# A change to a kernel

A Trainium2 kernel in raw Bass. Each change is traced through the code before it is run; then its result is given, and at the end why.

## The inputs

From the reference program:

~~~python
D_MODEL = 1024
BATCH = 1
SEQ = 512
DEPTH = 1
N_META = 16
CHUNK = 64
PAD = CHUNK - N_META
M_HEADS = 4
R_HEADS = 4
HEAD_DIM = D_MODEL // (M_HEADS + R_HEADS)
M_WIDTH = M_HEADS * HEAD_DIM
R_WIDTH = R_HEADS * HEAD_DIM
MIX_WIDTH = M_WIDTH + R_WIDTH
PROJ_WIDTH = 4 * M_WIDTH + 4 * R_WIDTH + 2 * M_HEADS
PEER_HEADS = 8
PEER_KEYS = 128
PEER_EXPERTS = PEER_KEYS * PEER_KEYS
PEER_TOPK = 16
PEER_QDIM = 256
PEER_TOKEN_BLOCK = 256
ROPE_BASE = 10000.0
EPS = 1e-6
kernel_name = "hymba_mlstm_retnet_peer_block"
F32 = jnp.float32
_drawn_inputs = setup_inputs
def setup_inputs(seed: int = 0) -> dict:
    key = jax.random.key(seed)
    ks = jax.random.split(key, 16)
    nrm = jax.random.normal
    x = nrm(ks[0], (BATCH, SEQ, D_MODEL), F32)
    meta_tokens = nrm(ks[1], (N_META, D_MODEL), F32)
    norm1_w = 1.0 + 0.01 * nrm(ks[2], (DEPTH, D_MODEL), F32)
    w_in = nrm(ks[3], (DEPTH, D_MODEL, PROJ_WIDTH), F32) * D_MODEL ** -0.5
    i_bias = 0.1 * nrm(ks[4], (DEPTH, M_HEADS), F32)
    f_bias = jnp.linspace(3.0, 6.0, M_HEADS, dtype=F32)[None, :] + 0.01 * nrm(ks[5], (DEPTH, M_HEADS), F32)
    gate_bias = jnp.concatenate([i_bias, f_bias], axis=-1)
    m_norm_w = 1.0 + 0.01 * nrm(ks[6], (DEPTH, M_WIDTH), F32)
    r_norm_w = 1.0 + 0.01 * nrm(ks[7], (DEPTH, R_WIDTH), F32)
    w_out = nrm(ks[8], (DEPTH, MIX_WIDTH, D_MODEL), F32) * MIX_WIDTH ** -0.5
    norm2_w = 1.0 + 0.01 * nrm(ks[9], (DEPTH, D_MODEL), F32)
    peer_w_query = nrm(ks[10], (DEPTH, D_MODEL, PEER_HEADS * PEER_QDIM), F32) * D_MODEL ** -0.5
    peer_sub_keys = nrm(ks[11], (DEPTH, 2, PEER_KEYS, PEER_QDIM // 2), F32) * (PEER_QDIM // 2) ** -0.5
    peer_w_down = nrm(ks[12], (DEPTH, PEER_EXPERTS, D_MODEL), F32) * D_MODEL ** -0.5
    peer_w_up = nrm(ks[13], (DEPTH, PEER_EXPERTS, D_MODEL), F32) * PEER_HEADS ** -0.5
    final_norm_w = 1.0 + 0.01 * nrm(ks[14], (D_MODEL,), F32)
    return {"x": x, "meta_tokens": meta_tokens, "norm1_w": norm1_w, "w_in": w_in,
            "gate_bias": gate_bias, "m_norm_w": m_norm_w, "r_norm_w": r_norm_w, "w_out": w_out,
            "norm2_w": norm2_w, "peer_w_query": peer_w_query, "peer_sub_keys": peer_sub_keys,
            "peer_w_down": peer_w_down, "peer_w_up": peer_w_up, "final_norm_w": final_norm_w}
def setup_inputs(seed=0):
    import zlib
    import numpy as np
    out = dict(_drawn_inputs(seed))
    spreads = {}
    factors = {'m_norm_w': 23.843, 'r_norm_w': 41.726, 'norm2_w': 21.29, 'final_norm_w': 33.123}
    for name, (base, spread) in spreads.items():
        noise = np.random.default_rng([zlib.crc32(name.encode()), seed]).standard_normal(out[name].shape)
        drawn = base * np.exp(spread * noise) if base else spread * noise
        out[name] = __import__('jax').numpy.asarray(drawn.astype(out[name].dtype))
    for name, factor in factors.items():
        out[name] = (out[name] * factor).astype(out[name].dtype)
    return out
~~~

## The kernel

This version passes the check below. Parts that the changes do not touch are left out, as marked.

~~~python
import math
from contextlib import ExitStack
import concourse.bass as bass
from concourse import mybir
F32 = mybir.dt.float32
F32R = mybir.dt.float32r
F16 = mybir.dt.float16
U32 = mybir.dt.uint32
ALU = mybir.AluOpType
ACT = mybir.ActivationFunctionType
AX = mybir.AxisListType
P = 128
D = 1024
KD = D // P
SEQ = 512
META = 16
TOK = SEQ + META
TT = SEQ // P
MH, RH = 4, 4
NH = MH + RH
PH = 8
TOPK = 16
EPS = 1e-6
SCALE = P ** -0.5
GSCALE = 4096.0
B_OUT = 4 * NH
B_OUT2 = B_OUT + 4
B_QUERY = B_OUT + KD
B_DOWN = B_QUERY + 2 * PH
B_UP = B_DOWN + P
B_END = B_UP + P
RING = 4
LEAD = 2
PRE = 4
PLAIN = 12
BUILD = 16
POST = P - PRE - TT * (PLAIN + BUILD)
PIECES = 16
BATCH = 4
PER_TILE = P // BATCH // BUILD
FIRST = 272
REST = TOK - FIRST
F_ROW = 32
G_ROWS = F_ROW + MH
KT = TT + 1
ROWS = [P] * TT + [TOK - TT * P]
T0 = [max(0, j * P - META) for j in range(KT)]
COLS = [SEQ - t0 for t0 in T0]
S_AT = [sum(COLS[:j]) for j in range(KT + 1)]
S_BANK = [(3, 0), (4, 0), (6, 0), (6, COLS[2]), (4, COLS[1])]
XS = slice(META, TOK)
NORM_OF = [0, 1, TT, 2, 3] + list(range(TT))
NORM_ROWS = [META if t == TT else P for t in NORM_OF]
NORM_COLS = [slice(0, META) if t == TT else slice(META + t * P, META + (t + 1) * P) for t in NORM_OF]
T_COS, T_SIN, T_DEC = 0, TOK, 2 * TOK
T_SWAP = T_DEC + RH * TOK
T_ONE = T_SWAP + P
T_MEAN = T_ONE + P
T_SEL = T_MEAN + P
T_END = T_SEL + MH * P
def mixer_peer_kernel(nc, x, meta, w_blocks, w_gates, gate_bias, gains, final_gain, keys, ident_in, table_in, out):
    a_dram = nc.dram_tensor("act_scratch", (P, P, SEQ), F32, kind="Internal").ap()
    g_dram = nc.dram_tensor("gate_scratch", (P, P, SEQ), F32, kind="Internal").ap()
    ctx = ExitStack()
    with ctx:
        def sb(name, shape, dt=F32, scope=ctx):
            return scope.enter_context(nc.sbuf_tensor(name, shape, dt))
        def sem(name):
            return ctx.enter_context(nc.semaphore(name))
# ... lines 70 to 77 left out
        gain = sb("gain", [P, 2 * KD + NH])
        sums = sb("sums", [P, 16])
        rstd = sb("rstd", [P, 16])
        fence_cell = sb("fence_cell", [P, 5])
        with ExitStack() as region:
            xn = sb("xn", [P, 2, D], scope=region)
            ntmp = sb("ntmp", [P, 2, KD, P], scope=region)
            junk = sb("junk", [P, D], scope=region)
            mt = sb("mt", [META, D], scope=region)
        with ExitStack() as region:
            topv = sb("topv", [P, TT, 2, PH, TOPK], scope=region)
            topi = sb("topi", [P, TT, 2, PH, TOPK], scope=region)
            cand = sb("cand", [P, PH, TOPK * TOPK], scope=region)
            tv = sb("tv", [P, PH, TOPK], scope=region)
            ti = sb("ti", [P, PH * TOPK], U32, scope=region)
            tj = sb("tj", [P, 2, PH * TOPK], U32, scope=region)
            tf = sb("tf", [P, 2, PH * TOPK], scope=region)
            dist = sb("dist", [P, PH, TOPK], scope=region)
            expd = sb("expd", [P, PH, TOPK], scope=region)
# ... lines 97 to 103 left out
        y_l = sb("y_l", [P, KD, SEQ], F32R)
        with ExitStack() as region:
            table = sb("table", [P, T_END], scope=region)
            qT = sb("qT", [P, 2, SEQ], scope=region)
            kT = sb("kT", [P, 2, TOK], scope=region)
            vT = sb("vT", [P, TOK], scope=region)
            v_tok = sb("v_tok", [P, 2, TT * P], scope=region)
            v_last = sb("v_last", [ROWS[TT], 2, P], scope=region)
            og = sb("og", [P, 2, SEQ], scope=region)
            eg = sb("eg", [P, SEQ], scope=region)
            decay = sb("decay", [P, max(S_AT[KT], 3 * TOK)], scope=region)
            probs = sb("probs", [P, max(S_AT[KT], 3 * TOK)], scope=region)
            floor = sb("floor", [P, SEQ], scope=region)
            hden = sb("hden", [P, SEQ], scope=region)
            hx = sb("hx", [P, SEQ], scope=region)
            hxc = sb("hxc", [P, SEQ], scope=region)
            hsq = sb("hsq", [P, SEQ], scope=region)
            hy = sb("hy", [P, SEQ], scope=region)
            q_raw = sb("q_raw", [P, SEQ], scope=region)
            k_raw = sb("k_raw", [P, TOK], scope=region)
            rot = sb("rot", [P, TOK], scope=region)
            gm = sb("gm", [MH, 2, TOK], scope=region)
            u_col = sb("u_col", [P, TT + 1, MH], scope=region)
            wg = sb("wg", [P, KD * G_ROWS], scope=region)
            wg_h = sb("wg_h", [P, KD * G_ROWS], F32R, scope=region)
            wg_l = sb("wg_l", [P, KD * G_ROWS], F32R, scope=region)
            gb = sb("gb", [G_ROWS, 1], scope=region)
        with ExitStack() as region:
            qx = sb("qx", [P, 2, SEQ], scope=region)
            sc = sb("sc", [P, 2, TT, P], scope=region)
            t8v = sb("t8v", [P, TT, 2, TOPK], scope=region)
            t8i = sb("t8i", [P, TT, 2, TOPK], U32, scope=region)
            sc_rest = sb("sc_rest", [P, 2, TT, P], scope=region)
            xn2 = sb("xn2", [P, 2, D], scope=region)
            ntmp2 = sb("ntmp2", [P, 2, KD, P], scope=region)
            junk_n2 = sb("junk_n2", [P, D], scope=region)
# ... lines 140 to 152 left out
        ps = ctx.enter_context(nc.psum_tensor("ps", [P, 8, 512], F32))
        w_loaded = [sem(f"w_loaded{i}") for i in range(RING)]
        w_hi, w_lo, w_used = sem("w_hi"), sem("w_lo"), sem("w_used")
        x_loaded = [sem(f"x_loaded{i}") for i in range(TT + 1)]
        c_loaded, wg_loaded = sem("c_loaded"), sem("wg_loaded")
        t_loaded = sem("t_loaded")
        nt_r, nt_xn, nt_tr, nt_f, nt_hi, nt_lo = (sem(n) for n in ("nt_r", "nt_xn", "nt_tr", "nt_f", "nt_hi", "nt_lo"))
        act_own, dve_own = sem("act_own"), sem("dve_own")
        wg_split_h, wg_split = sem("wg_split_h"), sem("wg_split")
        g_mm, g_an, g_ln, g_u, g_ut, g_ready = (sem(n) for n in ("g_mm", "g_an", "g_ln", "g_u", "g_ut", "g_ready"))
        pj_ev, s_done, p_done, den_done, pv_done, den_abs = (
            sem(n) for n in ("pj_ev", "s_done", "p_done", "den_done", "pv_done", "den_abs"))
        x_ready, mean_done, xc_ready, sq_ready, var_done, rstd_done = (sem(n) for n in ("x_ready", "mean_done", "xc_ready", "sq_ready", "var_done", "rstd_done"))
        y_ready, y_hi, y_lo, o_exp = (sem(n) for n in ("y_ready", "y_hi", "y_lo", "o_exp"))
        vt_done, vt_ev, bc_done, d_done, masked, sw_done, rope_done = (sem(n) for n in ("vt_done", "vt_ev", "bc_done", "d_done", "masked", "sw_done", "rope_done"))
        rows_done, mix_added = sem("rows_done"), sem("mix_added")
        qx_ready, sc_done, sc_ev, sc_used = (sem(n) for n in ("qx_ready", "sc_done", "sc_ev", "sc_used"))
        iota_ready = sem("iota_ready")
        chunk_free, dist_ready, exp_ready, route_ready, route_tr, oh_ready, gm_done, g_ev = (
# ... lines 172 to 177 left out
        block = ctx.enter_context(nc.Block())
        def table_cols(at, n, rows=P):
            return table[0:rows, at:at + n]
        def norm_bank(n):
            return 2 * (n % 2) if n <= TT else 2 * (n - TT - 1)
        @block.sync
        def _(sp):
            def known(v):
                return v if isinstance(v, int) else sp.snap(v)
# ... lines 187 to 198 left out
            for t in range(TT):
# ... lines 200 to 203 left out
                if t == 1:
                    sp.dma_start(mt[:, :], meta).then_inc(x_loaded[TT], 16)
                    sp.dma_start(wg[:, :], w_gates).then_inc(wg_loaded, 16)
                    sp.dma_start(gb[:, :], gate_bias).then_inc(wg_loaded, 16)
            for u in range(RING):
                load_weights(0, u)
            sp.dma_start(table[:, :], table_in).then_inc(t_loaded, 16)
            sp.dma_start(keys_t[:, :, :], keys).then_inc(t_loaded, 16)
            with sp.Fori(1, (B_DOWN + PRE) // RING) as q:
                for u in range(RING):
                    load_weights(q, u)
            def store_act(q, u):
                n = known(q * RING + u)
                ready = known(q * RING + (u + 1))
                sp.wait_ge(a_ready, ready)
                if isinstance(q, int):
                    dst = a_dram[n, :, :]
                else:
                    dst = a_dram[bass.ds(n, 1), :, :].rearrange("o p t -> p (o t)")
                sp.dma_start(dst, a_out[:, u % 2, :]).then_inc(a_stored[u % 2], 16)
            g_view = g_dram.rearrange("j p t -> p j t")
            def store_chunk(r, piece):
                js = slice(piece * P // PIECES, (piece + 1) * P // PIECES)
                if piece == 0:
                    sp.wait_ge(g_ev, known(r * (P // BATCH) + P // BATCH))
                cols = slice(r * P, (r + 1) * P) if isinstance(r, int) else bass.ds(known(r * P), P)
                sp.dma_start(g_view[:, js, cols], gchunk[:, js, :]).then_inc(chunk_free, 16)
            def down_unit(q, chunk=None, i=0, tiles=PLAIN):
                for u in range(RING):
                    b_unit = q + (B_DOWN // RING + (u + 6) // RING)
                    load_weights(b_unit, (u + 6) % RING)
                    if chunk is not None:
                        tile = i * RING + u
                        for piece in range(tile * PIECES // tiles, (tile + 1) * PIECES // tiles):
                            store_chunk(chunk, piece)
                    store_act(q, u)
# ... lines 240 to 243 left out
            with sp.Fori(1, TT) as r:
# ... lines 245 to 247 left out
                with sp.Fori(0, BUILD // RING) as i:
                    down_unit(at + i + PLAIN // RING)
            def load_ag(q, u, first=False):
                n = known(q * RING + u)
                free = known(q * RING + (u - RING + 1))
# ... lines 253 to 271 left out
            sp.dma_start(fgain[:, :], final_gain).then_inc(f_loaded, 16)
            def up_unit(q, weights=True):
                for u in range(RING):
                    if weights or u < RING - 6 % RING:
                        load_weights(q + (B_UP // RING + (u + 6) // RING), (u + 6) % RING)
                    load_ag(q + 1, u)
# ... lines 278 to 285 left out
        def _(pool):
            def split_low(q, u):
                pool.wait_ge(w_hi, q * RING + (u + 1))
                nc.gpsimd.tensor_tensor(w_l[:, u, :], raw[:, u, :], w_h[:, u, :].bitcast(F32), ALU.subtract).then_inc(w_lo, 1)
            for n in range(TT):
                cols = NORM_COLS[n]
                pool.wait_ge(nt_hi, n + 1)
                nc.gpsimd.tensor_tensor(xt_l[:, :, cols], ntmp[:, n % 2, :, 0:NORM_ROWS[n]], xt_h[:, :, cols].bitcast(F32),
                                        ALU.subtract).then_inc(nt_lo, 1)
            for b in range(LEAD):
                split_low(0, b)
            for h in range(NH + 1):
                for s in range(4):
                    if h < NH:
                        b = 4 * h + s + LEAD
                        split_low(b // RING, b % RING)
                    if s == 0 and 1 <= h <= MH:
                        pool.wait_ge(d_done, h)
                        for j in range(KT):
                            late = META if j == 0 else 0
                            blk = decay[0:ROWS[j], S_AT[j]:S_AT[j] + ROWS[j] - late]
# ... lines 307 to 309 left out
            for b in range(B_OUT + LEAD, B_QUERY):
                split_low(b // RING, b % RING)
            pool.wait_ge(y_lo, NH)
            nc.gpsimd.iota(iota16[:, :], [[1, P]], base=0, channel_multiplier=0,
                           allow_small_or_imprecise_dtypes=True).then_inc(iota_ready, 1)
            with pool.Fori(B_QUERY // RING, B_DOWN // RING) as q:
                for u in range(RING):
# ... lines 317 to 321 left out
        def _(act):
            own = [0]
            def link(ins):
                own[0] += 1
                ins.then_inc(act_own, 1)
                act.wait_ge(act_own, own[0])
            def split_high(q, u, first=False):
                act.wait_ge(w_loaded[u], q * 16 + 16)
                if not first:
                    act.wait_ge(w_used, q * RING + (u - RING + 1))
                nc.scalar.copy(w_h[:, u, :], raw[:, u, :]).then_inc(w_hi, 1)
            def high(b):
                split_high(b // RING, b % RING, first=b < RING)
            def inv_rms(src, n, scratch, ready, rows=P):
                link(nc.scalar.activation(scratch, src, ACT.Square, accum_out=sums[0:rows, n:n + 1]))
                link(nc.scalar.activation(sums[0:rows, n:n + 1], sums[0:rows, n:n + 1], ACT.Ln, bias=EPS, scale=1.0 / D))
                nc.scalar.activation(rstd[0:rows, n:n + 1], sums[0:rows, n:n + 1], ACT.Exp, scale=-0.5).then_inc(ready, 1)
            def high_xt(n):
                tmp = ntmp if n <= TT else ntmp2
                act.wait_ge(nt_f, n + 1)
                nc.scalar.copy(xt_h[:, :, NORM_COLS[n]], tmp[:, n % 2, :, 0:NORM_ROWS[n]]).then_inc(nt_hi, 1)
            nc.scalar.preload_act_table_set("natural_log_exp_and_others")
            for n in range(TT + 1):
# ... lines 345 to 348 left out
                if t == TT:
                    act.wait_ge(wg_loaded, 32)
                    nc.scalar.copy(wg_h[:, :], wg[:, :]).then_inc(wg_split_h, 1)
                if n >= 2:
                    high_xt(n - 2)
            high_xt(TT - 1)
            high_xt(TT)
            high(0)
            high(1)
            act.wait_ge(g_an, 1)
            link(nc.scalar.activation(hxc[0:MH, :], hx[0:MH, :], ACT.Exp))
            link(nc.scalar.activation(hxc[0:MH, 0:SEQ], hxc[0:MH, 0:SEQ], ACT.Ln, bias=1.0))
            act.wait_ge(g_an, 2)
            link(nc.scalar.activation(rot[0:MH, 0:META], rot[0:MH, 0:META], ACT.Exp))
            nc.scalar.activation(rot[0:MH, 0:META], rot[0:MH, 0:META], ACT.Ln, bias=1.0).then_inc(g_ln, 1)
            for h in range(NH + 1):
                is_m = h < MH
                pair = h % 2
                if h < NH:
                    high(4 * h + LEAD)
                if h >= 1:
                    g = h - 1
                    act.wait_ge(vt_done, g + 1)
                    if g >= 2:
                        act.wait_ge(pv_done, g - 1)
                    nc.scalar.copy(v_tok[:, g % 2, :], ps[:, 7, :])
                    nc.scalar.copy(v_last[:, g % 2, :], ps[0:ROWS[TT], 4, 0:P]).then_inc(vt_ev, 1)
                    if g < MH:
                        act.wait_ge(bc_done, g + 1)
                        act.wait_ge(g_ready, 1)
                        if g >= 1:
                            act.wait_ge(p_done, g)
                            act.wait_ge(x_ready, g)
                        for j in range(KT):
                            nc.scalar.activation(decay[0:ROWS[j], S_AT[j]:S_AT[j + 1]], ps[0:ROWS[j], 5, T0[j]:SEQ], ACT.Exp,
                                                 bias=u_col[0:ROWS[j], j, g:g + 1], scale=-1.0)
                        nc.scalar.activation(floor[:, :], ps[:, 6, :], ACT.Exp, scale=-1.0).then_inc(d_done, 1)
                    if g >= 1:
                        act.wait_ge(y_ready, g)
                        nc.scalar.copy(y_h[:, g - 1, :], hy[:, :]).then_inc(y_hi, 1)
                if h < NH:
                    act.wait_ge(w_used, 4 * h + 1)
                    if is_m:
                        if h >= 2:
                            act.wait_ge(s_done, h - 1)
                        nc.scalar.copy(qT[:, pair, :], ps[:, 0, :]).then_inc(pj_ev, 1)
                    else:
                        if h > MH:
                            act.wait_ge(rope_done, h - MH)
                        nc.scalar.copy(q_raw[:, :], ps[:, 0, :]).then_inc(pj_ev, 1)
                    high(4 * h + 1 + LEAD)
                    act.wait_ge(w_used, 4 * h + 2)
                    dst = kT[:, pair, :] if is_m else k_raw[:, :]
                    nc.scalar.copy(dst[:, 0:FIRST], ps[:, 1, 0:FIRST])
                    nc.scalar.copy(dst[:, FIRST:TOK], ps[:, 2, 0:REST]).then_inc(pj_ev, 1)
                if h >= 1:
                    g = h - 1
                    if g < MH:
                        act.wait_ge(den_done, g + 1)
                        nc.scalar.activation(hden[:, :], ps[:, 3, :], ACT.Abs).then_inc(den_abs, 1)
                    else:
                        act.wait_ge(pv_done, g + 1)
                        nc.scalar.copy(hx[:, :], ps[:, 7, :]).then_inc(x_ready, 1)
                if h < NH:
                    high(4 * h + 2 + LEAD)
                    act.wait_ge(w_used, 4 * h + 3)
                    nc.scalar.copy(vT[:, 0:FIRST], ps[:, 0, 0:FIRST])
                    nc.scalar.copy(vT[:, FIRST:TOK], ps[:, 2, REST:2 * REST]).then_inc(pj_ev, 1)
                if h >= 1:
                    act.wait_ge(xc_ready, h)
                    nc.scalar.activation(hsq[:, :], hxc[:, :], ACT.Square).then_inc(sq_ready, 1)
                if h < NH:
                    high(4 * h + 3 + LEAD)
                if h == NH - 1:
                    high(B_OUT + LEAD)
                if h < NH:
                    act.wait_ge(w_used, 4 * h + 4)
                    if h >= 2:
                        act.wait_ge(y_ready, h - 1)
                    if is_m:
                        nc.scalar.activation(og[:, pair, :], ps[:, 1, :], ACT.Exp, scale=-1.0).then_inc(pj_ev, 1)
                    else:
                        nc.scalar.copy(og[:, pair, :], ps[:, 1, :]).then_inc(pj_ev, 1)
                        act.wait_ge(pj_ev, 4 * h + 4)
                        nc.scalar.activation(eg[:, :], og[:, pair, :], ACT.Exp, scale=-1.0).then_inc(o_exp, 1)
                if h == NH - 1:
                    high(B_OUT + LEAD + 1)
                if h >= 1:
                    act.wait_ge(var_done, h)
                    link(nc.scalar.activation(hsq[:, :], ps[:, 3, :], ACT.Ln, bias=EPS))
                    nc.scalar.activation(hsq[:, :], hsq[:, :], ACT.Exp, scale=-0.5).then_inc(rstd_done, 1)
            act.wait_ge(y_ready, NH)
            nc.scalar.copy(y_h[:, NH - 1, :], hy[:, :]).then_inc(y_hi, 1)
            for b in range(B_OUT2, B_QUERY):
                high(b)
# ... lines 444 to 452 left out
            high_xt(2 * TT)
            def query(i, first=False):
                for p in range(2):
                    act.wait_ge(w_used, i * 2 + (B_QUERY + p + 1))
                    if not first:
                        act.wait_ge(sc_done, i * 2 + (p - 1))
                    nc.scalar.copy(qx[:, p, :], ps[:, p, :]).then_inc(qx_ready, 1)
                for p in range(2):
                    act.wait_ge(sc_done, i * 2 + (p + 1))
                    if not first:
                        act.wait_ge(sc_used, i * 2 + (p - 1))
                    nc.scalar.copy(sc[:, p, :, :], ps[:, 2 + p, :].rearrange("p (t n) -> p t n", t=TT)).then_inc(sc_ev, 1)
            for i in range(2):
                high(B_QUERY + 2 * i + LEAD)
                high(B_QUERY + 2 * i + 1 + LEAD)
                query(i, first=i == 0)
            with act.Fori(1, PH // 2) as i2:
                for half in range(2):
                    for p in range(2):
                        split_high(i2 + (B_QUERY // RING + half), (2 * half + p + LEAD) % RING)
                    query(i2 * 2 + half)
            def gelu(q, u, first=False):
                act.wait_ge(w_used, q * RING + (B_DOWN + u + 1))
                if not first:
                    act.wait_ge(a_stored[u % 2], q * 32 + 16 * (u // 2))
                nc.scalar.activation(a_out[:, u % 2, :], ps[:, u % 2, :], ACT.Gelu).then_inc(a_ready, 1)
            def down_tile(q, u, first=False):
                split_high(q + (B_DOWN // RING + (u + LEAD) // RING), (u + LEAD) % RING)
                gelu(q, u, first)
# ... lines 482 to 504 left out
            def high_ga(q, u, first=False):
                act.wait_ge(ga_done, q * RING + (u + 1))
                if not first:
                    act.wait_ge(w_used, q * RING + (B_UP + u - RING + 1))
                nc.scalar.copy(y_h[:, u, :], ga[:, u % 2, :]).then_inc(ga_hi, 1)
# ... lines 510 to 513 left out
            def up_tile(q, u):
                split_high(q + (B_UP // RING + (u + LEAD) // RING), (u + LEAD) % RING)
                high_ga(q + (u + LEAD) // RING, (u + LEAD) % RING, first=isinstance(q, int) and q == 0 and u < LEAD)
# ... lines 517 to 528 left out
        def _(dve):
            own = [0]
            def link(ins):
                own[0] += 1
                ins.then_inc(dve_own, 1)
                dve.wait_ge(dve_own, own[0])
            def scale_rows(n):
                t, rows = NORM_OF[n], NORM_ROWS[n]
                src = acc[:, t, :] if t < TT else mt[:, :]
                dve.wait_ge(nt_r, n + 1)
                if n >= 2:
                    dve.wait_ge(nt_tr, n - 1)
                nc.vector.tensor_scalar((xn if n <= TT else xn2)[0:rows, n % 2, :], src, rstd[0:rows, n:n + 1], None, ALU.mult).then_inc(nt_xn, 1)
            def apply_gain(n):
                width = NORM_ROWS[n]
                g0 = 0 if n <= TT else KD
                dve.wait_ge(nt_tr, n + 1)
                if n >= 2:
                    dve.wait_ge(nt_lo, n - 1)
                bank = norm_bank(n)
                src = ps[:, bank:bank + 2, :].rearrange("p b (k c) -> p (b k) c", c=P)
                nc.vector.tensor_tensor((ntmp if n <= TT else ntmp2)[:, n % 2, :, 0:width], src[:, :, 0:width],
                                        gain[:, g0:g0 + KD].unsqueeze(2).broadcast_to([P, KD, width]),
                                        ALU.mult).then_inc(nt_f, 1)
            def low_xt(n):
                cols = NORM_COLS[n]
                tmp = ntmp if n <= TT else ntmp2
                dve.wait_ge(nt_hi, n + 1)
                nc.vector.tensor_tensor(xt_l[:, :, cols], tmp[:, n % 2, :, :], xt_h[:, :, cols].bitcast(F32),
                                        ALU.subtract).then_inc(nt_lo, 1)
            dve.wait_ge(c_loaded, 32)
            for n in range(TT + 1):
                scale_rows(n)
                if NORM_OF[n] == TT:
                    dve.wait_ge(wg_split_h, 1)
                    nc.vector.tensor_tensor(wg_l[:, :], wg[:, :], wg_h[:, :].bitcast(F32), ALU.subtract).then_inc(wg_split, 1)
                if n >= 1:
                    apply_gain(n - 1)
            apply_gain(TT)
            dve.wait_ge(nt_lo, TT)
            low_xt(TT)
            gi, gf, gl = (probs[0:MH, k * TOK:(k + 1) * TOK] for k in range(3))
            gs, gu, g1 = (decay[0:MH, k * TOK:(k + 1) * TOK] for k in range(3))
            dve.wait_ge(g_mm, 1)
            dve.wait_ge(wg_loaded, 32)
            for gate, row in ((gi, 0), (gf, F_ROW)):
                rows = slice(row, row + MH)
                for dst, bank in ((slice(0, FIRST), 4), (slice(FIRST, TOK), 5)):
                    last = nc.vector.tensor_scalar(gate[:, dst], ps[rows, bank, 0:dst.stop - dst.start], gb[rows, :], None, ALU.add)
            link(last)
            nc.vector.scalar_tensor_tensor(hx[0:MH, :], gf[:, META:TOK], -1.0, gf[:, META:TOK], ALU.mult, ALU.min).then_inc(g_an, 1)
            nc.vector.scalar_tensor_tensor(rot[0:MH, 0:META], gf[:, 0:META], -1.0, gf[:, 0:META], ALU.mult, ALU.min).then_inc(g_an, 1)
            link(nc.vector.memset(g1, 1.0))
            dve.wait_ge(g_ln, 1)
            link(nc.vector.scalar_tensor_tensor(gl[:, META:TOK], gf[:, META:TOK], 0.0, hxc[0:MH, :], ALU.min, ALU.subtract))
            link(nc.vector.scalar_tensor_tensor(gl[:, 0:META], gf[:, 0:META], 0.0, rot[0:MH, 0:META], ALU.min, ALU.subtract))
            link(nc.vector.tensor_tensor_scan(gs, g1, gl, 0.0, ALU.mult, ALU.add))
            link(nc.vector.tensor_tensor(gu, gi, gs, ALU.subtract))
            link(nc.vector.tensor_tensor_scan(gm[:, 0, :], g1, gu, 0.0, ALU.mult, ALU.max))
            nc.vector.tensor_tensor(gm[:, 1, :], gm[:, 0, :], gs, ALU.add).then_inc(g_u, 1)
            dve.wait_ge(g_ut, 1)
            nc.vector.tensor_copy(u_col[:, 0:TT, :], ps[:, 3, 0:TT * MH].rearrange("p (t h) -> p t h", h=MH))
            nc.vector.tensor_copy(u_col[0:ROWS[TT], TT, :], ps[0:ROWS[TT], 3, TT * MH:(TT + 1) * MH]).then_inc(g_ready, 1)
            dve.wait_ge(t_loaded, 32)
            for h in range(NH + 1):
                if h >= 1:
                    g = h - 1
                    gp = g % 2
                    if g >= MH:
                        dve.wait_ge(sw_done, g - MH + 1)
                        if g >= 2:
                            dve.wait_ge(s_done, g - 1)
# ... lines 601 to 606 left out
                        link(nc.vector.tensor_tensor(kT[:, gp, :], k_raw[:, :], cos, ALU.mult))
                        nc.vector.tensor_tensor(kT[:, gp, :], kT[:, gp, :], rot[:, :], ALU.add).then_inc(rope_done, 1)
                    if g >= MH:
                        dve.wait_ge(o_exp, g - MH + 1)
# ... lines 611 to 613 left out
                    if g >= 1:
                        dve.wait_ge(y_hi, g)
                        nc.vector.tensor_tensor(y_l[:, g - 1, :], hy[:, :], y_h[:, g - 1, :].bitcast(F32), ALU.subtract).then_inc(y_lo, 1)
                    dve.wait_ge(s_done, g + 1)
                    if g < MH:
# ... lines 619 to 630 left out
                    last.then_inc(p_done, 1)
                    if g < MH:
                        dve.wait_ge(den_abs, g + 1)
                        link(nc.vector.tensor_tensor(hden[:, :], hden[:, :], floor[:, :], ALU.max))
                        dve.wait_ge(pj_ev, 4 * g + 4)
                        link(nc.vector.scalar_tensor_tensor(hden[:, :], og[:, gp, :], 1.0, hden[:, :], ALU.add, ALU.mult))
                        link(nc.vector.reciprocal(hden[:, :], hden[:, :]))
                        dve.wait_ge(pv_done, g + 1)
                        nc.vector.tensor_tensor(hx[:, :], ps[:, 7, :], hden[:, :], ALU.mult).then_inc(x_ready, 1)
                    dve.wait_ge(mean_done, g + 1)
                    nc.vector.tensor_tensor(hxc[:, :], hx[:, :], ps[:, 4, :], ALU.subtract).then_inc(xc_ready, 1)
                    dve.wait_ge(rstd_done, g + 1)
                    head_gain = gain[:, 2 * KD + g:2 * KD + g + 1]
                    if g < MH:
                        nc.vector.scalar_tensor_tensor(hy[:, :], hxc[:, :], head_gain, hsq[:, :], ALU.mult, ALU.mult).then_inc(y_ready, 1)
                    else:
                        link(nc.vector.scalar_tensor_tensor(hxc[:, :], hxc[:, :], head_gain, hsq[:, :], ALU.mult, ALU.mult))
                        nc.vector.tensor_tensor(hy[:, :], hxc[:, :], og[:, gp, :], ALU.mult).then_inc(y_ready, 1)
            dve.wait_ge(y_hi, NH)
            nc.vector.tensor_tensor(y_l[:, NH - 1, :], hy[:, :], y_h[:, NH - 1, :].bitcast(F32), ALU.subtract).then_inc(y_lo, 1)
            def add_sums(t, done, last_used, added):
                if t < TT - 1:
                    dve.wait_ge(done, t + 1)
                else:
                    dve.wait_ge(w_used, last_used)
                for half in range(2):
                    dst = acc[:, t, half * 512:(half + 1) * 512]
                    last = nc.vector.tensor_tensor(dst, dst, ps[:, 2 * t + half, :], ALU.add)
                last.then_inc(added, 1)
# ... lines 660 to 668 left out
            def fence(semaphore, value, cell=0):
                dve.wait_ge(semaphore, value)
                nc.vector.tensor_copy(fence_cell[:, 1 + cell:2 + cell], fence_cell[:, 0:1])
            class Steps:
                def __init__(self, index, size):
                    self.index, self.size, self.start, self.n = index, size, own[0], 0
                def step(self, ins):
                    self.n += 1
                    ins.then_inc(dve_own, 1)
                def value(self):
                    return self.index * self.size + (self.start + self.n)
                def end(self, times):
                    assert self.n == self.size
                    own[0] += self.size * times
# ... lines 683 to 714 left out
                def behind():
                    dve.wait_ge(dve_own, steps.value())
                def of_tile(tops, s):
                    return tops[:, bass.ds(r, 1), s, :, :].rearrange("p o h k -> p (o h) k")
# ... lines 719 to 784 left out
            steps.end(TT)
            def weigh(q, u, first=False):
                dve.wait_ge(ag_loaded[u], q * 32 + 32)
                if not first:
                    dve.wait_ge(ga_lo, q * RING + (u - 1))
                nc.vector.tensor_tensor(ga[:, u % 2, :], a_in[:, u, :], g_in[:, u, :], ALU.mult).then_inc(ga_done, 1)
                dve.wait_ge(ga_hi, q * RING + (u + 1))
                nc.vector.tensor_tensor(y_l[:, u, :], ga[:, u % 2, :], y_h[:, u, :].bitcast(F32), ALU.subtract).then_inc(ga_lo, 1)
            for u in range(RING):
                weigh(0, u, first=u < 2)
# ... lines 795 to 804 left out
        def _(pe):
            def three(out_ap, stat, mov, first=True, last=True):
                for i, (s_, m_) in enumerate(((stat[0], mov[0]), (stat[0], mov[1]), (stat[1], mov[0]))):
                    ins = nc.tensor.matmul(out_ap, s_, m_, start=first and i == 0, stop=last and i == 2)
                return ins
            def project(u, bank, width=SEQ, cols=XS, at=0):
                for k in range(KD):
                    ws = (w_h[:, u, k * P:(k + 1) * P], w_l[:, u, k * P:(k + 1) * P])
                    ins = three(ps[:, bank, at:at + width], ws, (xt_h[:, k, cols], xt_l[:, k, cols]), k == 0, k == KD - 1)
                return ins
            def norm_tile(n):
                rows = NORM_ROWS[n]
                pe.wait_ge(nt_xn, n + 1)
                if n >= 2:
                    pe.wait_ge(nt_f, n - 1)
                for k in range(KD):
                    bank = norm_bank(n) + k // 4
                    at = (k % 4) * P
                    ins = nc.tensor.transpose(ps[:, bank, at:at + rows], (xn if n <= TT else xn2)[0:rows, n % 2, k * P:(k + 1) * P], ident[0:rows, 0:rows])
                ins.then_inc(nt_tr, 1)
            pe.wait_ge(c_loaded, 32)
            for n in range(TT + 1):
                norm_tile(n)
            pe.wait_ge(wg_split, 1)
            for bank, cols in ((4, slice(0, FIRST)), (5, slice(FIRST, TOK))):
                pe.wait_ge(nt_lo, 3 if bank == 4 else TT + 1)
                for k in range(KD):
                    at = k * G_ROWS
                    ins = three(ps[0:G_ROWS, bank, 0:cols.stop - cols.start], (wg_h[:, at:at + G_ROWS], wg_l[:, at:at + G_ROWS]),
                                (xt_h[:, k, cols], xt_l[:, k, cols]), k == 0, k == KD - 1)
            ins.then_inc(g_mm, 1)
            def out_rows(j, banks):
                u = (B_OUT + j) % RING
                for bank in banks:
                    cols = slice((bank // 2) * P, (bank // 2 + 1) * P)
                    ins = three(ps[:, bank, :], (y_h[:, j, cols], y_l[:, j, cols]),
                                tuple(w_[:, u, (bank % 2) * 512:(bank % 2 + 1) * 512] for w_ in (w_h, w_l)), j == 0, j == KD - 1)
                return ins
            for h in range(NH + 1):
                is_m = h < MH
                g, gp = h - 1, (h - 1) % 2
                hp = h % 2
                def block_of(s):
                    b = 4 * h + s
                    pe.wait_ge(w_lo, b + 1)
                    if b >= 2:
                        pe.wait_ge(pj_ev, b - 1)
                    return b
# ... lines 853 to 883 left out
                if h >= 1:
                    pe.wait_ge(p_done, g + 1)
                    def over_keys(bank, stats):
                        for j in range(KT):
                            ins = nc.tensor.matmul(ps[:, bank, T0[j]:SEQ], stats[j], probs[0:ROWS[j], S_AT[j]:S_AT[j + 1]],
                                                   start=j == 0, stop=j == KT - 1)
                        return ins
                    if g < MH:
                        over_keys(3, [table_cols(T_ONE, P, rows) for rows in ROWS]).then_inc(den_done, 1)
                    over_keys(7, [v_tok[:, gp, j * P:(j + 1) * P] for j in range(TT)] + [v_last[:, gp, :]]).then_inc(pv_done, 1)
                if h < NH:
                    b = block_of(2)
                    project(b % RING, 0, FIRST, slice(0, FIRST))
                    pe.wait_ge(pj_ev, 4 * h + 2)
                    project(b % RING, 2, REST, slice(FIRST, TOK), REST).then_inc(w_used, 1)
                if h == NH:
                    for j in range(2):
                        out_rows(j, (5,))
                if h >= 1:
                    pe.wait_ge(x_ready, g + 1)
                    nc.tensor.matmul(ps[:, 4, :], table_cols(T_MEAN, P), hx[:, :], start=True, stop=True).then_inc(mean_done, 1)
                if h < NH:
                    b = block_of(3)
                    project(b % RING, 1).then_inc(w_used, 1)
                if h == NH:
                    for j in range(4):
                        if j >= 2:
                            out_rows(j, (5,))
                    out_rows(0, (6,))
                if h >= 1:
                    pe.wait_ge(sq_ready, g + 1)
                    nc.tensor.matmul(ps[:, 3, :], table_cols(T_MEAN, P), hsq[:, :], start=True, stop=True).then_inc(var_done, 1)
                if h < NH:
                    if is_m:
                        if h == 0:
                            pe.wait_ge(t_loaded, 32)
                            pe.wait_ge(g_u, 1)
                            for j in range(TT):
                                nc.tensor.transpose(ps[:, 3, j * MH:(j + 1) * MH],
                                                    decay[0:MH, TOK + j * P:TOK + (j + 1) * P], ident[0:MH, 0:MH])
                            nc.tensor.transpose(ps[0:ROWS[TT], 3, TT * MH:(TT + 1) * MH], decay[0:MH, TOK + TT * P:2 * TOK],
                                                ident[0:MH, 0:MH]).then_inc(g_ut, 1)
                        for bank, row in ((5, 0), (6, 1)):
                            ins = nc.tensor.matmul(ps[:, bank, :], table[0:MH, T_SEL + h * P:T_SEL + (h + 1) * P], gm[:, row, META:TOK],
                                                   start=True, stop=True)
                        ins.then_inc(bc_done, 1)
                    else:
                        pe.wait_ge(pj_ev, 4 * h + 3)
                        swap = table_cols(T_SWAP, P)
                        nc.tensor.matmul(ps[:, 5, :], swap, q_raw[:, :], start=True, stop=True)
                        nc.tensor.matmul(ps[:, 6, :], swap, k_raw[:, 0:SEQ], start=True, stop=True)
                        nc.tensor.matmul(ps[:, 2, 0:META], swap, k_raw[:, SEQ:TOK], start=True, stop=True).then_inc(sw_done, 1)
                    pe.wait_ge(pj_ev, 4 * h + 3)
                    for j in range(TT):
                        nc.tensor.transpose(ps[:, 7, j * P:(j + 1) * P], vT[:, j * P:(j + 1) * P], ident[:, :])
                    nc.tensor.transpose(ps[0:META, 4, 0:P], vT[:, SEQ:TOK], ident[:, :]).then_inc(vt_done, 1)
            def add_rows(u, slot, first, last, order=range(TT), before={}):
                for t in order:
                    if t in before:
                        before[t]()
                    cols = slice(t * P, (t + 1) * P)
                    for i, (y_, w_) in enumerate(((y_h, w_h), (y_h, w_l), (y_l, w_h))):
                        for half in range(2):
                            ins = nc.tensor.matmul(ps[:, 2 * t + half, :], y_[:, slot, cols], w_[:, u, half * 512:(half + 1) * 512],
                                                   start=first and i == 0, stop=last and i == 2)
                return ins
# ... lines 950 to 973 left out
            pe.wait_ge(nt_lo, 2 * TT + 1)
            def query(i, u0, first=False):
                for p in range(2):
                    pe.wait_ge(w_lo, i * 2 + (B_QUERY + p + 1))
                    if not first:
                        pe.wait_ge(qx_ready, i * 2 + (p - 1))
                    if first:
                        project(u0 + p, p, half, slice(META + half, TOK), half).then_inc(w_used, 1)
                    else:
                        project(u0 + p, p).then_inc(w_used, 1)
# ... lines 984 to 1012 left out
                def turn_routing():
                    pe.wait_ge(route_ready, r + 1)
                    for i in range(3):
                        ins = nc.tensor.transpose(ps[:, 4, i * P:(i + 1) * P], route[:, i, :], ident[:, :])
                    ins.then_inc(route_tr, 1)
# ... lines 1018 to 1020 left out
                def gate_batch(n):
                    pe.wait_ge(oh_ready, r * (P // BATCH) + (n + 1))
                    if n >= 2:
                        pe.wait_ge(g_ev, r * (P // BATCH) + (n - 1))
                    for c in range(BATCH):
                        for part in (1, 2):
                            ins = nc.tensor.matmul(ps[:, 2 + n % 2, c * P:(c + 1) * P], onehot[:, n % 2, 0, c, :],
                                                   onehot[:, n % 2, part, c, :], start=part == 1, stop=part == 2)
                    ins.then_inc(gm_done, 1)
# ... lines 1030 to 1039 left out
            def up_tile(q, u, first=False, last=False):
                pe.wait_ge(w_lo, q * RING + (B_UP + u + 1))
                pe.wait_ge(ga_lo, q * RING + (u + 1))
                if first:
                    add_rows(u, u, first, last, order=(1, 2, 3, 0),
                             before={0: lambda: pe.wait_ge(a_ready, P)}).then_inc(w_used, 1)
                else:
                    add_rows(u, u, first, last).then_inc(w_used, 1)
# ... lines 1048 to 1083 left out
def kernel(x, meta_tokens, norm1_w, w_in, gate_bias, m_norm_w, r_norm_w, w_out, norm2_w,
# ... lines 1085 to 1088 left out
    def columns(w):
        w = np.asarray(w)
        n = w.shape[1] // P
        return w.reshape(KD, P, n, P).transpose(2, 1, 0, 3).reshape(n, P, D)
    def gate_rows(g):
        rows = np.zeros(g.shape[:-1] + (G_ROWS,), g.dtype)
        rows[..., :MH] = g[..., :MH]
        rows[..., F_ROW:] = g[..., MH:]
        return rows
# ... lines 1098 to 1119 left out
    for name in arrays:
        arrays[name] = np.ascontiguousarray(arrays[name])
        args[name] = nc.dram_tensor("in_" + name, arrays[name].shape, F32, kind="ExternalInput").ap()
    out = nc.dram_tensor("out_dram", (1, SEQ, D), F32, kind="ExternalOutput").ap()
# ... lines 1124 to 1128 left out
~~~

## The check

Each version is built for the chip and then run in the instruction-level simulator with its race detector on. The run must end, and the outputs must be finite and agree with the reference within bounds. A version can fail by a data race, a semaphore race, a deadlock, NaN or inf, wrong values, a read of memory that it has not written, or a refusal by the build. The simulator fills memory that was never written with NaN and refuses most reads of bytes that still belong to an earlier tile.

## Change 1, to the kernel above

~~~diff
--- before.py
+++ after.py
@@ -122,7 +122,13 @@
             q_raw = sb("q_raw", [P, SEQ], scope=region)
             k_raw = sb("k_raw", [P, TOK], scope=region)
             rot = sb("rot", [P, TOK], scope=region)
+            part_h = sb("part_h", [P, SEQ], F32R, scope=region)
+            part_l = sb("part_l", [P, SEQ], F32R, scope=region)
+            mean_r = sb("mean_r", [P, P], F32R, scope=region)
+            sel_r = sb("sel_r", [MH, MH * P], F32R, scope=region)
             gm = sb("gm", [MH, 2, TOK], scope=region)
+            gm_h = sb("gm_h", [MH, 2, TOK], F32R, scope=region)
+            gm_l = sb("gm_l", [MH, 2, TOK], F32R, scope=region)
             u_col = sb("u_col", [P, TT + 1, MH], scope=region)
             wg = sb("wg", [P, KD * G_ROWS], scope=region)
             wg_h = sb("wg_h", [P, KD * G_ROWS], F32R, scope=region)
@@ -159,6 +165,8 @@
         nt_r, nt_xn, nt_tr, nt_f, nt_hi, nt_lo = (sem(n) for n in ("nt_r", "nt_xn", "nt_tr", "nt_f", "nt_hi", "nt_lo"))
         act_own, dve_own = sem("act_own"), sem("dve_own")
         wg_split_h, wg_split = sem("wg_split_h"), sem("wg_split")
+        const_ready, gm_hi, gm_lo = sem("const_ready"), sem("gm_hi"), sem("gm_lo")
+        x_hi, x_lo, sq_hi, sq_lo = (sem(n) for n in ("x_hi", "x_lo", "sq_hi", "sq_lo"))
         g_mm, g_an, g_ln, g_u, g_ut, g_ready = (sem(n) for n in ("g_mm", "g_an", "g_ln", "g_u", "g_ut", "g_ready"))
         pj_ev, s_done, p_done, den_done, pv_done, den_abs = (
             sem(n) for n in ("pj_ev", "s_done", "p_done", "den_done", "pv_done", "den_abs"))
@@ -294,6 +302,9 @@
                                         ALU.subtract).then_inc(nt_lo, 1)
             for b in range(LEAD):
                 split_low(0, b)
+            pool.wait_ge(t_loaded, 32)
+            nc.gpsimd.tensor_copy(mean_r[:, :], table_cols(T_MEAN, P))
+            nc.gpsimd.tensor_copy(sel_r[:, :], table_cols(T_SEL, MH * P, MH)).then_inc(const_ready, 1)
             for h in range(NH + 1):
                 for s in range(4):
                     if h < NH:
@@ -361,6 +372,9 @@
             act.wait_ge(g_an, 2)
             link(nc.scalar.activation(rot[0:MH, 0:META], rot[0:MH, 0:META], ACT.Exp))
             nc.scalar.activation(rot[0:MH, 0:META], rot[0:MH, 0:META], ACT.Ln, bias=1.0).then_inc(g_ln, 1)
+            def split_gm():
+                act.wait_ge(g_u, 1)
+                nc.scalar.copy(gm_h[:, :, :], gm[:, :, :]).then_inc(gm_hi, 1)
             for h in range(NH + 1):
                 is_m = h < MH
                 pair = h % 2
@@ -408,15 +422,20 @@
                         nc.scalar.activation(hden[:, :], ps[:, 3, :], ACT.Abs).then_inc(den_abs, 1)
                     else:
                         act.wait_ge(pv_done, g + 1)
+                        nc.scalar.copy(part_h[:, :], ps[:, 7, :]).then_inc(x_hi, 1)
                         nc.scalar.copy(hx[:, :], ps[:, 7, :]).then_inc(x_ready, 1)
                 if h < NH:
                     high(4 * h + 2 + LEAD)
+                    if h == 0:
+                        split_gm()
                     act.wait_ge(w_used, 4 * h + 3)
                     nc.scalar.copy(vT[:, 0:FIRST], ps[:, 0, 0:FIRST])
                     nc.scalar.copy(vT[:, FIRST:TOK], ps[:, 2, REST:2 * REST]).then_inc(pj_ev, 1)
                 if h >= 1:
                     act.wait_ge(xc_ready, h)
                     nc.scalar.activation(hsq[:, :], hxc[:, :], ACT.Square).then_inc(sq_ready, 1)
+                    act.wait_ge(sq_ready, h)
+                    nc.scalar.copy(part_h[:, :], hsq[:, :]).then_inc(sq_hi, 1)
                 if h < NH:
                     high(4 * h + 3 + LEAD)
                 if h == NH - 1:
@@ -588,6 +607,8 @@
             nc.vector.tensor_tensor(gm[:, 1, :], gm[:, 0, :], gs, ALU.add).then_inc(g_u, 1)
             dve.wait_ge(g_ut, 1)
             nc.vector.tensor_copy(u_col[:, 0:TT, :], ps[:, 3, 0:TT * MH].rearrange("p (t h) -> p t h", h=MH))
+            dve.wait_ge(gm_hi, 1)
+            nc.vector.tensor_tensor(gm_l[:, :, :], gm[:, :, :], gm_h[:, :, :].bitcast(F32), ALU.subtract).then_inc(gm_lo, 1)
             nc.vector.tensor_copy(u_col[0:ROWS[TT], TT, :], ps[0:ROWS[TT], 3, TT * MH:(TT + 1) * MH]).then_inc(g_ready, 1)
             dve.wait_ge(t_loaded, 32)
             for h in range(NH + 1):
@@ -637,8 +658,14 @@
                         link(nc.vector.reciprocal(hden[:, :], hden[:, :]))
                         dve.wait_ge(pv_done, g + 1)
                         nc.vector.tensor_tensor(hx[:, :], ps[:, 7, :], hden[:, :], ALU.mult).then_inc(x_ready, 1)
+                    if g >= MH:
+                        dve.wait_ge(x_ready, g + 1)
+                        dve.wait_ge(x_hi, g - MH + 1)
+                        nc.vector.tensor_tensor(part_l[:, :], hx[:, :], part_h[:, :].bitcast(F32), ALU.subtract).then_inc(x_lo, 1)
                     dve.wait_ge(mean_done, g + 1)
                     nc.vector.tensor_tensor(hxc[:, :], hx[:, :], ps[:, 4, :], ALU.subtract).then_inc(xc_ready, 1)
+                    dve.wait_ge(sq_hi, g + 1)
+                    nc.vector.tensor_tensor(part_l[:, :], hsq[:, :], part_h[:, :].bitcast(F32), ALU.subtract).then_inc(sq_lo, 1)
                     dve.wait_ge(rstd_done, g + 1)
                     head_gain = gain[:, 2 * KD + g:2 * KD + g + 1]
                     if g < MH:
@@ -833,6 +860,9 @@
                     ins = three(ps[0:G_ROWS, bank, 0:cols.stop - cols.start], (wg_h[:, at:at + G_ROWS], wg_l[:, at:at + G_ROWS]),
                                 (xt_h[:, k, cols], xt_l[:, k, cols]), k == 0, k == KD - 1)
             ins.then_inc(g_mm, 1)
+            def by_constant(bank, constant, high_part, low_part):
+                nc.tensor.matmul(ps[:, bank, :], constant, high_part, start=True, stop=False)
+                return nc.tensor.matmul(ps[:, bank, :], constant, low_part, start=False, stop=True)
             def out_rows(j, banks):
                 u = (B_OUT + j) % RING
                 for bank in banks:
@@ -901,7 +931,11 @@
                         out_rows(j, (5,))
                 if h >= 1:
                     pe.wait_ge(x_ready, g + 1)
-                    nc.tensor.matmul(ps[:, 4, :], table_cols(T_MEAN, P), hx[:, :], start=True, stop=True).then_inc(mean_done, 1)
+                    if g < MH:
+                        nc.tensor.matmul(ps[:, 4, :], table_cols(T_MEAN, P), hx[:, :], start=True, stop=True).then_inc(mean_done, 1)
+                    else:
+                        pe.wait_ge(x_lo, g - MH + 1)
+                        by_constant(4, mean_r[:, :], part_h[:, :], part_l[:, :]).then_inc(mean_done, 1)
                 if h < NH:
                     b = block_of(3)
                     project(b % RING, 1).then_inc(w_used, 1)
@@ -911,21 +945,22 @@
                             out_rows(j, (5,))
                     out_rows(0, (6,))
                 if h >= 1:
-                    pe.wait_ge(sq_ready, g + 1)
-                    nc.tensor.matmul(ps[:, 3, :], table_cols(T_MEAN, P), hsq[:, :], start=True, stop=True).then_inc(var_done, 1)
+                    pe.wait_ge(sq_lo, g + 1)
+                    by_constant(3, mean_r[:, :], part_h[:, :], part_l[:, :]).then_inc(var_done, 1)
                 if h < NH:
                     if is_m:
                         if h == 0:
                             pe.wait_ge(t_loaded, 32)
+                            pe.wait_ge(const_ready, 1)
                             pe.wait_ge(g_u, 1)
                             for j in range(TT):
                                 nc.tensor.transpose(ps[:, 3, j * MH:(j + 1) * MH],
                                                     decay[0:MH, TOK + j * P:TOK + (j + 1) * P], ident[0:MH, 0:MH])
                             nc.tensor.transpose(ps[0:ROWS[TT], 3, TT * MH:(TT + 1) * MH], decay[0:MH, TOK + TT * P:2 * TOK],
                                                 ident[0:MH, 0:MH]).then_inc(g_ut, 1)
+                            pe.wait_ge(gm_lo, 1)
                         for bank, row in ((5, 0), (6, 1)):
-                            ins = nc.tensor.matmul(ps[:, bank, :], table[0:MH, T_SEL + h * P:T_SEL + (h + 1) * P], gm[:, row, META:TOK],
-                                                   start=True, stop=True)
+                            ins = by_constant(bank, sel_r[:, h * P:(h + 1) * P], gm_h[:, row, XS], gm_l[:, row, XS])
                         ins.then_inc(bc_done, 1)
                     else:
                         pe.wait_ge(pj_ev, 4 * h + 3)
~~~

### Trace

1. The diff, hunk by hunk.
   - SBUF: `part_h`, `part_l` [128,512], `mean_r` [128,128], `sel_r` [4,512], and `gm_h`, `gm_l` [4,2,528] join the mixer region, all F32R.
   - Semaphores: `const_ready`, `gm_hi`, `gm_lo`, `x_hi`, `x_lo`, `sq_hi`, `sq_lo`.
   - Pool: waits `t_loaded` 32, then copies the constants out of `table`.
   - ACT: `split_gm` at h=0; copies `ps` bank 7 to `part_h` for g>=4; copies `hsq` to `part_h` for every head.
   - DVE: writes `gm_l`, then `part_l` for the mean (g>=4) and for the variance (every g).
   - PE: `by_constant` into bank 4 (g>=4), bank 3 (every g), and banks 5 and 6 (h<4).

2. `gm` at h=0. Could the new waits close a cycle? ACT raises `g_ln` before its loop, DVE then reaches `.then_inc(g_u, 1)`, and ACT's `act.wait_ge(g_u, 1)` needs nothing later. PE raises `g_ut` before `pe.wait_ge(gm_lo, 1)`. DVE waits `g_ut`, then `gm_hi`, and raises `gm_lo`. No cycle. The DVE read of `gm` is ordered through `g_u`, ACT and `gm_hi`, and row 0 was already linked before row 1.

3. Constants. Is `mean_r` complete when only the `sel_r` copy increments? The Trainium skill's GPSIMD page has each Q7 core take instructions in FIFO order, and completion needs all eight cores, idle ones included. PE waits `const_ready` 1 at h=0, ahead of every `by_constant`. `t_loaded` comes from two SP DMAs of 16 each, whose issue does not depend on this Pool wait as far as printed (load_weights is partly left out). Source and destination lie in SBUF, which Pool may access.

4. `part_h`, heads g=0, 4 and 7. At g=0 the only write follows `sq_ready` 1; DVE reads it after `sq_hi` 1, PE after `sq_lo` 1, and ACT passes `var_done` 1 before the next write. At g=4 ACT writes it from bank 7 (`x_hi`=1); DVE waits `x_ready` 5 and `x_hi` 1, and PE waits `x_lo` 1. The second write waits `xc_ready` 5, which follows `mean_done` 5, hence both readers. At g=7 the counts are `x_hi` 4, `x_lo` 4, `sq_hi` 8, `sq_lo` 8, each matching its wait. Nothing overlaps.

5. `part_l` and `hsq`. The g=4 mean write follows `rstd_done` 4, after the variance matmul of g=3. The variance write follows `mean_done` 5. ACT's Ln over `hsq` waits `var_done`, which needs `sq_lo`, so DVE's read of `hsq` has ended.

6. PSUM. Bank 7 is now read twice by ACT for g>=4; the second copy carries `x_ready`, and ACT is strict FIFO in the skill, so PE's later transposes into bank 7 stay behind both. Each `by_constant` pair uses start on the first matmul and none on the second, in one bank with no other group between them. 512 columns fit one bank.

7. Values. 1/128 and selector entries of 1 presumably survive the F32R copy (_tables is partly left out), while the variable operand keeps high and low parts. `part_h` is taken from the same bank-7 data as `hx`, so high plus low rebuilds it. Nothing wrong appears.

8. Space: do 15 KiB more fit? Growth per partition: 2048 + 2048 + 512 + 2048 + 4224 + 4224 = 15104 bytes. The narrow [4,...] tensors count in full, because the allocator reserves their bytes on all partitions.

9. The mixer region before the change, in bytes. `T_END` = 6·528 + 3·128 + 512 = 4064, so `table` is 16256. Then qT 4096, kT 4224, vT 2112, v_tok 4096, v_last 1024, og 4096, eg 2048: running sum 37952. `COLS` = 512, 400, 272, 144, 16, sum 1344 < 1584, so decay and probs are 6336 each: 50624. floor, hden, hx, hxc, hsq, hy and q_raw are 7·2048: 64960. k_raw and rot 4224: 69184. gm 4224, u_col 80, three wg tensors 3456, gb 4: 76948. After the change: 92052.

10. What else must be live during the mixer. Some declarations are left out, but index use fixes minimum sizes. `acc[:, t, half * 512:...]` over 4 tiles holds 16384, and add_sums later accumulates into it. `xt_h` and `xt_l` with 8 by 528 columns take 33792. `raw`, `w_h`, `w_l` with four slots of 1024 columns take 49152. `y_h` and `y_l` [P,8,512] gather all heads: 32768. Sum 132096. `ident` adds 512, `gain` 96, `sums` and `rstd` 128, `fence_cell` 20. All are live beside the mixer region, so no scope can alias them away.

11. Totals. Before: 132096 + 756 + 76948 = 209800, plus `keys_t`, about 1 KiB, and padding. After: 224904 plus the same. The skill's SBUF page gives 224 KiB active, less a 16 KiB DMA-descriptor scratch, about 208 KiB usable = 212992. The earlier version fits with roughly 2 to 3 KiB left; the new one exceeds it by 11912 bytes before `keys_t`. Could freed regions absorb the growth? The regions of `xn` and `topv` can lie under `y_h` and `y_l`, but the sum in step 10 counts only simultaneously live buffers, so overlaying cannot lower it. The one escape would be a smaller scratch set where `nc` is made (kernel is partly left out): under 229376 bytes it would fit. No printed line shows such a setting.

12. Weighing. Synchronisation, operand engines and accumulation groups all close; the riskiest access, the reuse of `part_h` at g>=4, closes at `act.wait_ge(xc_ready, h)`. What remains is allocation, met first, while the kernel is built: about 220 KiB live against about 208 KiB usable. The forecast is a refusal for lack of SBUF space, with the left-out construction of `nc` as the main doubt.

Verdict before the run: the build refuses it (chance of passing: 30 in 100).

### Result

The version was refused by the build.

~~~text
AssertionError: ran out of SBUF while allocating tensor gm (dt.float32[4, 2, 528]); need 4224B, have 3104B (base=226240, top=229344)
  line 1159, in kernel: mixer_peer_kernel(nc, args["x"], args["meta"], args["w_blocks"], args["w_gates"], args["gate_bias"],
  line 129, in mixer_peer_kernel: gm = sb("gm", [MH, 2, TOK], scope=region)
  line 67, in sb: return scope.enter_context(nc.sbuf_tensor(name, shape, dt))
~~~

## Trying a fix

Step 11 found this overflow. The message's `gm` needs 4224 bytes at base 226240, with 3104 left below top 229344; `gm_h`, `gm_l` and the gate tensors still follow. The new operands need dead storage: late slots of `y_h` and `y_l`, unused until those heads finish.

~~~diff
--- before.py
+++ after.py
@@ -123,11 +123,6 @@
             k_raw = sb("k_raw", [P, TOK], scope=region)
             rot = sb("rot", [P, TOK], scope=region)
-            part_h = sb("part_h", [P, SEQ], F32R, scope=region)
-            part_l = sb("part_l", [P, SEQ], F32R, scope=region)
             mean_r = sb("mean_r", [P, P], F32R, scope=region)
-            sel_r = sb("sel_r", [MH, MH * P], F32R, scope=region)
             gm = sb("gm", [MH, 2, TOK], scope=region)
-            gm_h = sb("gm_h", [MH, 2, TOK], F32R, scope=region)
-            gm_l = sb("gm_l", [MH, 2, TOK], F32R, scope=region)
             u_col = sb("u_col", [P, TT + 1, MH], scope=region)
             wg = sb("wg", [P, KD * G_ROWS], scope=region)
@@ -158,4 +153,7 @@
             junk2 = sb("junk2", [P, D], scope=region)
         ps = ctx.enter_context(nc.psum_tensor("ps", [P, 8, 512], F32))
+        gm_h, gm_l = y_h[0:MH, MH:MH + 2, :], y_l[0:MH, MH:MH + 2, :]
+        sel_r = y_h[0:MH, NH - 2, :]
+        part_h, part_l = y_h[:, NH - 1, :], y_l[:, NH - 1, :]
         w_loaded = [sem(f"w_loaded{i}") for i in range(RING)]
         w_hi, w_lo, w_used = sem("w_hi"), sem("w_lo"), sem("w_used")
@@ -304,4 +302,5 @@
                 split_low(0, b)
             pool.wait_ge(t_loaded, 32)
+            pool.wait_ge(g_u, 1)
             nc.gpsimd.tensor_copy(mean_r[:, :], table_cols(T_MEAN, P))
             nc.gpsimd.tensor_copy(sel_r[:, :], table_cols(T_SEL, MH * P, MH)).then_inc(const_ready, 1)
@@ -375,5 +374,5 @@
             def split_gm():
                 act.wait_ge(g_u, 1)
-                nc.scalar.copy(gm_h[:, :, :], gm[:, :, :]).then_inc(gm_hi, 1)
+                nc.scalar.copy(gm_h[:, :, :], gm[:, :, XS]).then_inc(gm_hi, 1)
             for h in range(NH + 1):
                 is_m = h < MH
@@ -609,5 +608,5 @@
             nc.vector.tensor_copy(u_col[:, 0:TT, :], ps[:, 3, 0:TT * MH].rearrange("p (t h) -> p t h", h=MH))
             dve.wait_ge(gm_hi, 1)
-            nc.vector.tensor_tensor(gm_l[:, :, :], gm[:, :, :], gm_h[:, :, :].bitcast(F32), ALU.subtract).then_inc(gm_lo, 1)
+            nc.vector.tensor_tensor(gm_l[:, :, :], gm[:, :, XS], gm_h[:, :, :].bitcast(F32), ALU.subtract).then_inc(gm_lo, 1)
             nc.vector.tensor_copy(u_col[0:ROWS[TT], TT, :], ps[0:ROWS[TT], 3, TT * MH:(TT + 1) * MH]).then_inc(g_ready, 1)
             dve.wait_ge(t_loaded, 32)
@@ -961,5 +960,5 @@
                             pe.wait_ge(gm_lo, 1)
                         for bank, row in ((5, 0), (6, 1)):
-                            ins = by_constant(bank, sel_r[:, h * P:(h + 1) * P], gm_h[:, row, XS], gm_l[:, row, XS])
+                            ins = by_constant(bank, sel_r[:, h * P:(h + 1) * P], gm_h[:, row, :], gm_l[:, row, :])
                         ins.then_inc(bc_done, 1)
                     else:
~~~

Only `mean_r`, 512 bytes, remains of the 15104; the total ends near 227904, below 229344. `bc_done` 4 precedes reuse of slots 4 to 6, and `y_ready` 8 reuse of slot 7. Pool's `g_u` wait keeps its `sel_r` write behind the normalisation buffers that likely share those bytes, without a cycle. Doubts are the left-out `y_h` declaration and faults of the split that the allocation error hid. Chance of passing: 80 in 100.

The patched version passed the check.

The run confirms that the moved operands fit and that no race or wrong value appears; the patched version was not run on a chip. The patch cures the fault and keeps the change. Pool's `g_u` wait gives up overlap of its later `split_low` calls with the gate work. That wait guesses at a layout in left-out lines, and no run tested it alone. `mean_r` keeps its own 512 bytes; no other place needs mending.

## Why change 1 failed

The deciding rule is that the tensors whose scopes are open together, each counted at its full bytes per partition, must end within the builder's top. The refusal shows both the limit and that a four-row tensor is charged in full. What protected these lines before the change was slack: about 1996 bytes, padding aside, against a growth of 15104, which leaves an overrun of 13108.

On a chip. The build refuses this version, so no program exists and nothing reaches a chip.

The trace in hindsight. The forecast was right, by the right cause. Steps 8 and 9 and the totals in steps 10 and 11 decided it.

Step 11 is false where it says that the sum "counts only simultaneously live buffers, so overlaying cannot lower it". Step 10 is false in the same way where it says that all its buffers are live beside the mixer region, "so no scope can alias them away". `y_h` and `y_l` hold nothing before h = 2, and their last slots stay empty until the last heads. The patched version keeps five of the six new operands in slots 4 to 7.

Steps 10 and 11 rested on inferred sizes and on a 16 KiB scratch. The result settles the doubt about a smaller scratch: no such setting rescued the version. The refusal left the synchronisation closures in steps 2 to 6 unrun. The patched version ran the same split with its storage moved and one Pool wait added, and the race detector reported nothing.

To carry over. When a change adds scratch tensors to a nearly full SBUF region, total every tensor's bytes per partition, narrow ones at full cost, against the space left, and check which counted tensors are dead before others are first written.
